# A change to a kernel

A Trainium2 kernel in Tile. Each change is traced through the code before it is run; then its result is given, and at the end why.

## The inputs

From the reference program:

~~~python
D_MODEL = 1024
BATCH = 1
SEQ = 512
DEPTH = 1
CTX_LEN = 256
GRID_W = 64
MIX_WIDTH = 2 * D_MODEL
SSD_DINNER = MIX_WIDTH // 2
SSD_HEADDIM = 64
SSD_HEADS = SSD_DINNER // SSD_HEADDIM
SSD_GROUPS = 2
SSD_STATE = 64
SSD_CHUNK = 128
SSD_CONV_CH = SSD_DINNER + 2 * SSD_GROUPS * SSD_STATE
GDN_WIDTH = MIX_WIDTH - SSD_DINNER
GDN_HEADDIM = 128
GDN_HEADS = GDN_WIDTH // GDN_HEADDIM
GDN_CHUNK = 64
GDN_CONV_CH = 3 * GDN_WIDTH
CONV_K = 5
N_DIR = 2
D_FF = 4 * D_MODEL
EPS = 1e-6
IN_SIZES = (SSD_DINNER, SSD_CONV_CH, N_DIR * SSD_HEADS, GDN_CONV_CH, GDN_WIDTH, N_DIR * GDN_HEADS, N_DIR * GDN_HEADS)
IN_DIM = sum(IN_SIZES)
kernel_name = 'hybrid_ssd_gdn_dit_block'
_first_inputs = setup_inputs
_narrow_inputs = setup_inputs
~~~

The reference program's inputs, by name, type and shape:

~~~text
x: float32 [1, 512, 1024]
c: float32 [1, 1024]
ctx: float32 [1, 256, 1024]
c_ctx: float32 [1024]
w_mod: float32 [1, 1024, 6144]
b_mod: float32 [1, 6144]
norm1_g: float32 [1, 1024]
w_in: float32 [1, 1024, 6464]
ssd_conv_w: float32 [1, 5, 1280]
ssd_conv_b: float32 [1, 1280]
ssd_dt_bias: float32 [1, 2, 16]
ssd_A_log: float32 [1, 2, 16]
ssd_D: float32 [1, 16]
ssd_norm_g: float32 [1, 1024]
gdn_conv_w: float32 [1, 5, 3072]
gdn_dt_bias: float32 [1, 2, 8]
gdn_A_log: float32 [1, 2, 8]
gdn_norm_g: float32 [1, 128]
w_out: float32 [1, 2048, 1024]
norm2_g: float32 [1, 1024]
w_mlp1: float32 [1, 1024, 4096]
w_mlp2: float32 [1, 4096, 1024]
final_g: float32 [1024]
~~~

## The kernel

This version passes the check below. Parts that the changes do not touch are left out, as marked.

~~~python
from contextlib import ExitStack
import concourse.bass as bass
import concourse.tile as tile
from concourse import mybir
from concourse.masks import make_identity
from concourse._compat import with_exitstack
F32 = mybir.dt.float32
F32R = mybir.dt.float32r
AF = mybir.ActivationFunctionType
ALU = mybir.AluOpType
PSUM = bass.MemoryType.PSUM
DRAM = bass.MemoryType.DRAM
P = 128
DM = 1024
KB = DM // P
LAT = 512
CTX = 256
TOK = LAT + CTX
NCH = TOK // P
NLC = LAT // P
ROW = 64
FF = 4096
EPS = 1e-6
NEG = -1.0e30
C_Z, C_X, C_B, C_C, C_DT, C_Q, C_K, C_V, C_G, C_A, C_BE = (
    0, 1024, 2048, 2176, 2304, 2336, 3360, 4384, 5408, 6432, 6448)
FWD = [4, 5, 0, 1, 2, 3]
BWD = [5, 4, 3, 2, 1, 0]
# ... lines 29 to 34 left out
):
    nc = tc.nc
    ACT, DVE, POOL, PE, SP = nc.scalar, nc.vector, nc.gpsimd, nc.tensor, nc.sync
    if dbg is None:
        dbg = lambda name, ap: None
    def pool(name, bufs=1, side=None, space=None, rw=None):
        kw = {}
        if side:
            kw["side"] = side
        if space:
            kw["space"] = space
        if rw:
            kw["reuse_waits"] = rw
        st = ctx.enter_context(ExitStack())
        return st.enter_context(tc.tile_pool(name=name, bufs=bufs, **kw)), st.close
    def mm(o, lhsT, rhs, start=True, stop=True):
        PE.matmul(o, lhsT=lhsT, rhs=rhs, start=start, stop=stop)
    def tr(o, i, n=P):
        PE.transpose(o, i, ident[:n, :n])
    def act(o, i, f, **kw):
        ACT.activation(out=o, in_=i, func=f, **kw)
    def cast(o, i):
        act(o, i, AF.Copy)
    def stt(o, a, s, b, op0, op1, eng=None):
        (eng or DVE).scalar_tensor_tensor(out=o, in0=a, scalar=s, in1=b, op0=op0, op1=op1)
    def tt(o, a, b, op, eng=None):
        (eng or DVE).tensor_tensor(out=o, in0=a, in1=b, op=op)
    def ts(o, a, s1, op0, s2=None, op1=None):
        kw = {} if op1 is None else {"op1": op1}
        DVE.tensor_scalar(out=o, in0=a, scalar1=s1, scalar2=s2, op0=op0, **kw)
    def vcopy(o, i):
        DVE.tensor_copy(out=o, in_=i)
    def recip(o, i):
        DVE.reciprocal(out=o, in_=i)
    def dma(o, i):
        SP.dma_start(out=o, in_=i)
    def bcast(ap, shape):
        return ap.to_broadcast(shape)
# ... lines 73 to 75 left out
    cp, _ = pool("const")
    wp, _ = pool("wpipe")
    dp, _ = pool("dram", space=DRAM)
# ... lines 79 to 82 left out
    def mxt(shape, name, pl=None, tag="mx"):
        return (pl or mx).tile(shape, F32, tag=tag, name=name)
    ident = cp.tile([P, P], F32, name="ident")
    make_identity(nc, ident)
    triU = cp.tile([P, P], F32, name="triU")
    triL = cp.tile([P, P], F32, name="triL")
    ones = cp.tile([P, P], F32, name="ones")
    onesg = cp.tile([P, P], F32, name="onesg")
    epst = cp.tile([P, 2], F32, name="epst")
# ... lines 92 to 95 left out
    for t_, pat, cm_ in ((triU, 1, -1), (triL, -1, 1)):
        POOL.memset(t_, 1.0)
        POOL.affine_select(out=t_, in_=t_, pattern=[[pat, P]], compare_op=ALU.is_ge, fill=0.0, base=0, channel_multiplier=cm_)
    POOL.memset(ones, 1.0)
    POOL.memset(onesg, 1.0 / 512)
    rowsD = dp.tile([64, TOK], F32, name="rowsD")
    yD = [dp.tile([2, P, LAT], F32, name=f"yD{kp}") for kp in range(8)]
    xcD = dp.tile([8, P, LAT], F32, name="xcD")
    rsD = dp.tile([2, LAT], F32, name="rsD")
    gD = dp.tile([4, DM], F32, name="gD")
    zD = dp.tile([8, P, LAT], F32, name="zD")
    kvD = dp.tile([8, 3, P, TOK], F32, name="kvD")
    qgD = dp.tile([8, 2, P, LAT], F32, name="qgD")
    mD = dp.tile([8, P, 2, LAT], F32, name="mD")
    invF = dp.tile([4, 2, P, 12 * P], F32, name="invF")
    blkD = dp.tile([4, 48, 1024], F32, name="blkD")
    invD = dp.tile([4, 2, 2, 48, 1024], F32, name="invD")
    sbD = dp.tile([4, P, TOK], F32, name="sbD")
    xkD = dp.tile([8, P, NCH, P], F32, name="xkD")
    vcol = cp.tile([P, 99], F32, name="vcol")
    scw = cp.tile([P, 50], F32, name="scw")
    gcw = cp.tile([P, 120], F32, name="gcw")
    hcb = cp.tile([P, 10], F32, name="hcb")
    sil = cp.tile([P, 2, KB], F32, name="sil")
    modc = cp.tile([P, 16, 2], F32, name="modc")
    Gc = cp.tile([P, KB, 2], F32, name="Gc")
    dcol = cp.tile([P, 8], F32, name="dcol")
    hggt = cp.tile([P, 1], F32, name="hggt")
    hgg = hggt[:, 0:1]
    hH = hp.tile([P, KB, TOK], F32R, name="hH")
    hL = hp.tile([P, KB, TOK], F32R, name="hL")
    V_B, V_N1, V_N2, V_SG, V_GG, V_CB = 0, 48, 56, 64, 72, 73
    class Weights:
        def __init__(self, order):
            self.order, self.st, self.hl = order, {}, {}
        def load(self, i):
            if i >= len(self.order) or i in self.st:
                return
            src, name = self.order[i]
            st = wp.tile([P, 1024], F32, tag="st", bufs=2, name=f"st_{name}")
            if callable(src):
                src(st)
            else:
                n = src.shape[1]
                dma(st.rearrange("p (k n) -> p k n", n=n), src.rearrange("(k p) n -> p k n", p=P))
            self.st[i] = st
        def split(self, i, half, leng=None):
            if i >= len(self.order):
                return
            self.load(i)
            name = self.order[i][1]
            if half == 0:
                self.hl[i] = (wp.tile([P, 1024], F32R, tag="wH", bufs=2, name=f"wH_{name}"),
                              wp.tile([P, 1024], F32R, tag="wL", bufs=2, name=f"wL_{name}"))
            H, L = self.hl[i]
            c_ = slice(512 * half, 512 * half + 512)
            cast(H[:, c_], self.st[i][:, c_])
            tt(L[:, c_], self.st[i][:, c_], H[:, c_].bitcast(F32), ALU.subtract, leng or POOL)
    def small_src(st):
        v = st.rearrange("p (k n) -> p k n", n=P)
        POOL.memset(st, 0.0)
        wv = w_in2.rearrange("(k p) n -> p k n", p=P)
        for d in range(2):
            dma(v[:, :, 32 * d:32 * d + 16], wv[:, :, C_DT + 16 * d:C_DT + 16 * d + 16])
            dma(v[:, :, 32 * d + 16:32 * d + 24], wv[:, :, C_A + 8 * d:C_A + 8 * d + 8])
        dma(v[:, :, 64:80], wv[:, :, C_BE:C_BE + 16])
    def wcols(c0):
        return w_in2[:, c0:c0 + P]
    s0, close_s0 = pool("stage0")
    wm = {i: s0.tile([P, KB, 512], F32, tag="wm", bufs=3, name=f"wm{i}") for i in (0, 2, 1, 3)}
    xs = s0.tile([P, 4, DM], F32, name="xs")
    cs = s0.tile([P, 2, DM], F32, name="cs")
    vrow = s0.tile([P, P], F32, name="vrow")
    crow = s0.tile([50, P], F32, name="crow")
    grow = s0.tile([120, P], F32, name="grow")
# ... lines 171 to 187 left out
    for hh in range(2):
# ... lines 189 to 198 left out
    chalf = s0.tile([P, 16], F32, name="chalf")
    cth0 = s0.tile([P, 16], F32, name="cth0")
# ... lines 201 to 203 left out
    ss0 = s0.tile([P, 6], F32, name="ss0")
    rs0 = s0.tile([P, 6], F32, name="rs0")
    junk = s0.tile([P, DM], F32, name="junk")
    xT = s0.tile([P, KB, TOK], F32, name="xT")
    src6 = [xs[:, i, :] for i in range(4)] + [cs[:, i, :] for i in range(2)]
    def xnorm():
        for i in range(6):
            act(junk, src6[i], AF.Square, accum_out=ss0[:, i:i + 1])
        act(rs0, ss0, AF.Sqrt, scale=1.0 / DM, bias=eps_c)
        recip(rs0, rs0)
        for i in range(6):
            ts(src6[i], src6[i], rs0[:, i:i + 1], ALU.mult)
    def xtrans(k):
        pa = mxt([P, LAT], f"xtp{k}", m0)
        pb = mxt([P, CTX], f"xtq{k}", m0)
        for i in range(4):
            tr(pa[:, i * P:(i + 1) * P], xs[:, i, k * P:(k + 1) * P])
        for i in range(2):
            tr(pb[:, i * P:(i + 1) * P], cs[:, i, k * P:(k + 1) * P])
        cast(xT[:, k, 0:LAT], pa)
        vcopy(xT[:, k, LAT:], pb)
    def hmod(k):
        for (a, b, s) in ((0, LAT, 0), (LAT, TOK, 1)):
            ts(xT[:, k, a:b], xT[:, k, a:b], Gc[:, k, s:s + 1], ALU.mult, modc[:, k, s:s + 1], ALU.add)
        cast(hH[:, k, :], xT[:, k, :])
        tt(hL[:, k, :], xT[:, k, :], hH[:, k, :].bitcast(F32), ALU.subtract)
    def modrow(j):
        mp = mxt([2, 512], f"mp{j}", m0)
        for k in range(KB):
            mm(mp, sil[:, :, k], wm[j][:, k, :], k == 0, k == KB - 1)
        mrow = s0.tile([2, 512], F32, tag="mrow", bufs=2, name=f"mrow{j}")
        cast(mrow, mp)
        return mrow
    def modcol(j, mrow):
        mt = mxt([P, 4, 2], f"mt{j}", m0)
        for q in range(4):
            tr(mt[:, q, :], mrow[:, q * P:(q + 1) * P], 2)
        tt(modc[:, 4 * j:4 * j + 4, :], mt, bcast(vcol[:, V_B + 4 * j:V_B + 4 * j + 4].unsqueeze(2), [P, 4, 2]), ALU.add)
        if j >= 2:
            q0 = 4 * (j - 2)
            stt(Gc[:, q0:q0 + 4, :], modc[:, 8 + q0:12 + q0, :], 1.0,
                bcast(vcol[:, V_N1 + q0:V_N1 + q0 + 4].unsqueeze(2), [P, 4, 2]), ALU.add, ALU.mult)
# ... lines 246 to 263 left out
    sm = cp.tile([P, 4], F32, name="sm")
# ... lines 265 to 274 left out
    gcol = cp.tile([P, NCH, 64], F32, name="gcol")
    bc = cp.tile([P, NCH, 64], F32, name="bc")
    wst = cp.tile([P, NCH, 64], F32, name="wst")
    dec = cp.tile([P, NCH, 64], F32, name="dec")
    eg = cp.tile([P, NCH, 64], F32, name="eg")
    dcat = cp.tile([P, 5, 16], F32, name="dcat")
    r2 = cp.tile([P, 8, NCH], F32, name="r2")
    nr2 = cp.tile([P, 8, NCH], F32, name="nr2")
    nrin = cp.tile([P, 8, NCH], F32, name="nrin")
    nber = cp.tile([P, 8, 2, NCH], F32, name="nber")
    rowsV = rowsD.rearrange("(d h) t -> h d t", d=2)
    cv, close_cv = pool("conv", side="right", rw="tile")
    items = [("sm", small_src, True)]
    def item(n_, i):
        c0 = {"k": C_K, "v": C_V, "q": C_Q, "g": C_G, "x": C_X, "z": C_Z}[n_]
        items.append((f"{n_}{i}", wcols(c0 + P * i), n_ in "kvx"))
# ... lines 291 to 301 left out
    W = Weights([(src, name) for name, src, _ in items])
    posts = {}
    pos = [0]
# ... lines 305 to 308 left out
    def proj():
        i = pos[0]
        pos[0] += 1
        name, _, cx = items[i]
        W.split(i + 1, 0)
        W.split(i + 1, 1)
        W.load(i + 2)
        H, L = W.hl.pop(i)
        Hv = H.rearrange("p (k n) -> p k n", n=P)
        Lv = L.rearrange("p (k n) -> p k n", n=P)
        pl = pj.tile([P, LAT], F32, tag="pl", bufs=2, name=f"pl_{name}")
        pc = pj.tile([P, CTX], F32, tag="pc", bufs=1, name=f"pc_{name}") if cx else None
        for ps, a, b in ((pl, 0, LAT), (pc, LAT, TOK)):
            if ps is not None:
                for k in range(KB):
                    for m, (w_, h_) in enumerate(((Hv, hH), (Hv, hL), (Lv, hH))):
                        mm(ps, w_[:, k, :], h_[:, k, a:b], k == 0 and m == 0, k == KB - 1 and m == 2)
        posts[name if name == "sm" else name[0]](name, pl, pc)
    def upto(name):
        while pos[0] < len(items):
            last = items[pos[0]][0] == name
            proj()
            if last:
                break
    def conv(pl, pc, wc, bcol, outl, outc, name):
        y = cv.tile([P, TOK], F32, tag="cy", bufs=2, name=f"cy_{name}")
        th = cv.tile([P, TOK], F32, tag="cth", bufs=1, name=f"cth_{name}")
        kw = dict(scale=wc(2))
        if bcol is not None:
            kw["bias"] = bcol
        parts = [(pl, 0, LAT, outl, ROW)]
        if pc is not None:
            parts.append((pc, LAT, TOK, outc, CTX))
        for (ps, a, b, oo, rw) in parts:
            act(y[:, a:b], ps, AF.Identity, **kw)
            xv = ps.rearrange("p (r w) -> p r w", w=rw)
            yv = y[:, a:b].rearrange("p (r w) -> p r w", w=rw)
            for t in (0, 1, 3, 4):
                d = t - 2
                lo, hi = max(0, -d), rw - max(0, d)
                stt(yv[:, :, lo:hi], xv[:, :, lo + d:hi + d], wc(t), yv[:, :, lo:hi], ALU.mult, ALU.add)
            act(th[:, a:b], y[:, a:b], AF.Tanh)
            stt(oo, th[:, a:b], 1.0, y[:, a:b], ALU.add, ALU.mult)
    swc = lambda t: (lambda i: scw[:, 10 * i + t:10 * i + t + 1])
    gwc = lambda t: (lambda i: gcw[:, 24 * i + t:24 * i + t + 1])
    def split6(t0, t1, n):
        return t0[:, n * P:(n + 1) * P] if n < NLC else t1[:, (n - NLC) * P:(n - NLC + 1) * P]
    def chunks(ap):
        return ap.rearrange("p (n j) -> p n j", j=P)
    def post_sm(name, pl, pc):
        R = 80
        T = {n_: cv.tile([R, TOK], F32, tag=tg, bufs=2, name=n_)
# ... lines 361 to 379 left out
        gT = cv.tile([P, NCH, 64], F32, tag="w2", bufs=2, name="gT")
        lT = cv.tile([P, NCH, R], F32, tag="w2", bufs=2, name="lT")
# ... lines 382 to 412 left out
        for s in range(1, 5):
            vcopy(dcat[0:64, s, :], dec[0:64, FWD[s], 0:16])
            vcopy(dcat[64:128, s, :], dec[64:128, BWD[s], 32:48])
    def tokmajor(src, name):
        t0 = mxt([P, LAT], f"{name}t0")
        t1 = mxt([P, CTX], f"{name}t1")
        for n in range(NCH):
            tr(split6(t0, t1, n), src[:, n * P:(n + 1) * P])
        return t0, t1
    box_bc = {}
    def post_B(name, pl, pc):
        BT = cv.tile([P, TOK], F32, tag="BT", bufs=1, name="BT")
        box_bc["B"] = BT
        conv(pl, pc, swc(8), hcb[:, 8:9], BT[:, 0:LAT], BT[:, LAT:], "B")
        Bt_ = cv.tile([P, NCH, P], F32, tag="tokm", bufs=2, name="Btok")
        t0, t1 = tokmajor(BT, "B")
        cast(Bt_[:, 0:NLC, :], chunks(t0))
        vcopy(Bt_[:, NLC:, :], chunks(t1))
        dma(sbD[0], Bt_.rearrange("p n j -> p (n j)"))
    def post_C(name, pl, pc):
        CT = cv.tile([P, LAT], F32, tag="w2", bufs=2, name="CT")
        conv(pl, None, swc(9), hcb[:, 9:10], CT, None, "C")
        for g in range(2):
            q = slice(64 * g, 64 * g + 64)
            sp_ = mxt([P, NLC, P], f"Sp{g}")
            for n in range(NLC):
                mm(sp_[:, n, :], box_bc["B"][q, n * P:(n + 1) * P], CT[q, n * P:(n + 1) * P])
            ss = cv.tile([P, LAT], F32, tag="w2", bufs=2, name=f"Ss{g}")
            cast(ss, sp_.rearrange("p n i -> p (n i)"))
            dma(sbD[1 + g, :, 0:LAT], ss)
        dma(sbD[3, :, 0:LAT], CT)
    def post_x(name, pl, pc):
        ct = int(name[1:])
        xT_ = cv.tile([P, TOK], F32, tag="vT", bufs=2, name=f"xT{ct}")
        conv(pl, pc, swc(ct), hcb[:, ct:ct + 1], xT_[:, 0:LAT], xT_[:, LAT:], name)
        xt = cv.tile([P, NCH, P], F32, tag="tokm", bufs=2, name=f"xt{ct}")
        dma(xcD[ct], xT_[:, 0:LAT])
        t0, t1 = tokmajor(xT_, name)
        cast(xt[:, 0:NLC, :], chunks(t0))
        cast(xt[:, NLC:, :], chunks(t1))
        dma(xkD[ct], xt)
    kTs = {}
    def post_k(name, pl, pc):
        h = int(name[1:])
        kT = kTs[h] = cv.tile([P, TOK], F32, tag="kT", bufs=4, name=f"kT{h}")
        conv(pl, pc, gwc(8 + h), None, kT[:, 0:LAT], kT[:, LAT:], name)
        dma(kvD[h, 2], kT)
        kt = cv.tile([P, NCH, P], F32, tag="tokm", bufs=2, name=f"kt{h}")
        jk = cv.tile([P, P], F32, tag="jk", bufs=1, name=f"jk{h}")
        t0, t1 = tokmajor(kT, name)
        for n in range(NCH):
            act(jk, split6(t0, t1, n), AF.Square, accum_out=r2[:, h, n:n + 1])
        cast(kt[:, 0:NLC, :], chunks(t0))
        cast(kt[:, NLC:, :], chunks(t1))
        dma(kvD[h, 0], kt.rearrange("p n j -> p (n j)"))
        if h % 2 == 0:
            return
        hs = slice(h - 1, h + 1)
        ts(r2[:, hs, :], r2[:, hs, :], EPS, ALU.add)
        act(nrin[:, hs, :], r2[:, hs, :], AF.Sqrt)
        ts(nrin[:, hs, :], nrin[:, hs, :], -1.0, ALU.mult)
        recip(nr2[:, hs, :], r2[:, hs, :])
        ts(nr2[:, hs, :], nr2[:, hs, :], -1.0, ALU.mult)
        for h_ in (h - 1, h):
            for d in range(2):
                tt(nber[:, h_, d, :], wst[:, :, 32 * d + 16 + h_], nr2[:, h_, :], ALU.mult)
    def post_v(name, pl, pc):
        h = int(name[1:])
        vT = cv.tile([P, TOK], F32, tag="vT", bufs=2, name=f"vT{h}")
        conv(pl, pc, gwc(16 + h), None, vT[:, 0:LAT], vT[:, LAT:], name)
        vt = cv.tile([P, NCH, P], F32, tag="tokm", bufs=2, name=f"vt{h}")
        t0, t1 = tokmajor(vT, name)
        for n in range(NCH):
            act(vt[:, n, :], split6(t0, t1, n), AF.Copy, scale=nrin[:, h, n:n + 1])
        dma(kvD[h, 1], vt.rearrange("p n j -> p (n j)"))
    def post_q(name, pl, pc):
        h = int(name[1:])
        qT = cv.tile([P, LAT], F32, tag="w2", bufs=2, name=f"qT{h}")
        conv(pl, None, gwc(h), None, qT, None, name)
        dma(qgD[h, 0], qT)
    def gate(name, pl, dst):
        th = (zc if name[0] == "z" else cv).tile([P, LAT], F32, tag="w2", bufs=2, name=f"th_{name}")
        act(th, pl, AF.Tanh, scale=0.5)
        stt(th, th, 1.0, pl, ALU.add, ALU.mult)
        dma(dst, th)
    posts.update(sm=post_sm, B=post_B, C=post_C, x=post_x, k=post_k, v=post_v, q=post_q,
                 g=lambda name, pl, pc: gate(name, pl, qgD[int(name[1:]), 1]),
                 z=lambda name, pl, pc: gate(name, pl, zD[int(name[1:])]))
    def evac(o, i, eng):
        (cast if eng is ACT else vcopy)(o, i)
    def masked(rw, n):
        for d_, pat, cm_ in ((0, 1, -1), (1, -1, 1)):
            POOL.affine_select(out=rw[:, d_], in_=rw[:, d_], pattern=[[0, n], [pat, P]], compare_op=ALU.is_ge, fill=NEG,
                               base=0, channel_multiplier=cm_)
    iv, close_iv = pool("inv", rw="tile")
    ip, close_ip = pool("invp", space=PSUM, rw="tile")
    kqt = lambda shape, name: ip.tile(shape, F32, tag="kq", bufs=1, name=name)
    zzt = lambda shape, name: ip.tile(shape, F32, tag="zz", bufs=2, name=name)
    ND = iv.tile([112, 32, 32], F32, name="ND")
    YD = iv.tile([112, 32, 32], F32, name="YD")
    TD = iv.tile([112, 256], F32, name="TD")
    Yf = iv.tile([P, 12, P], F32, name="Yf")
    Yb = iv.tile([P, 12, P], F32, name="Yb")
    X = iv.tile([P, 12, 96], F32, name="X")
    POOL.memset(ND, 0.0)
    POOL.memset(YD, 0.0)
    POOL.memset(X, 0.0)
    POOL.memset(Yf, 0.0)
    POOL.memset(Yb, 0.0)
    NDf = ND.rearrange("p j i -> p (j i)")
    YDf = YD.rearrange("p j i -> p (j i)")
    def inverse(b):
        hs = [2 * b, 2 * b + 1]
        At = iv.tile([P, 2, NCH, P], F32, tag="At", bufs=2, name=f"At{b}")
        for hh, h in enumerate(hs):
            rwL = iv.tile([P, 2, NLC, P], F32, tag="rwL", bufs=2, name=f"rwL{h}")
            rwC = iv.tile([P, 2, 2, P], F32, tag="rwC", bufs=2, name=f"rwC{h}")
            dma(rwL.rearrange("p d n i -> p d (n i)"), rowsV[16 + h, :, 0:LAT].partition_broadcast(P))
            dma(rwC.rearrange("p d n i -> p d (n i)"), rowsV[16 + h, :, LAT:TOK].partition_broadcast(P))
            qT = iv.tile([P, LAT], F32, tag="qT", bufs=2, name=f"qTr{h}")
            dma(qT, qgD[h, 0])
            masked(rwL, NLC)
            masked(rwC, 2)
            for d in range(2):
# ... lines 537 to 541 left out
            for n0, n1 in ((0, NLC), (NLC, NCH)):
# ... lines 543 to 553 left out
            dma(mD[h], rwL.rearrange("p d n i -> p d (n i)"))
# ... lines 555 to 560 left out
        vcopy(ND[64:112], YD[64:112].rearrange("p j i -> p i j"))
        POOL.affine_select(out=YD, in_=ND, pattern=[[-1, 32], [1, 32]], compare_op=ALU.is_ge, fill=0.0, base=-1, channel_multiplier=0)
# ... lines 563 to 568 left out
        vcopy(ND, YD.rearrange("p j i -> p i j"))
# ... lines 570 to 572 left out
        def blk(v, d):
            return invD[b, v, d].rearrange("(c b) (j i) -> b j c i", b=4, i=32)
# ... lines 575 to 584 left out
        z1 = zzt([P, 12, 32], f"z1_{b}")
# ... lines 586 to 592 left out
        Z1 = iv.tile([P, 12, 32], F32, tag="Z", bufs=1, name=f"Z1_{b}")
# ... lines 594 to 610 left out
        Z2 = iv.tile([P, 12, 64], F32, tag="Z", bufs=1, name=f"Z2_{b}")
# ... lines 612 to 626 left out
        for d, y in ((0, Yf), (1, Yb)):
            dma(invF[b, d], y.rearrange("p c i -> p (c i)"))
    proj()
    for b in range(4):
        upto(f"q{2 * b + 1}")
        inverse(b)
    upto("g7")
# ... lines 634 to 637 left out
    sxt = lambda shape, name: sx.tile(shape, F32, tag="sx", name=name)
    def scan_load(b):
        hs = [2 * b, 2 * b + 1]
        Y = [gd.tile([P, 12, P], F32, tag=f"Y{d}", bufs=1, name=f"Ys{b}_{d}") for d in range(2)]
        for d in range(2):
            dma(Y[d].rearrange("p c i -> p (c i)"), invF[b, d])
        kT = gd.tile([P, 2, TOK], F32, tag="kT", bufs=1, name=f"kTs{b}")
        kt = gd.tile([P, 2, NCH, P], F32, tag="kt", bufs=1, name=f"ktr{b}")
        vt = gd.tile([P, 2, NCH, P], F32, tag="vt", bufs=1, name=f"vtr{b}")
        M = gd.tile([P, 2, 2, NLC, P], F32, tag="M", bufs=1, name=f"M{b}")
        qT = gd.tile([P, 2, LAT], F32, tag="qT", bufs=1, name=f"qTs{b}")
        for hh, h in enumerate(hs):
            dma(vt[:, hh].rearrange("p n j -> p (n j)"), kvD[h, 1])
            dma(kT[:, hh], kvD[h, 2])
            dma(kt[:, hh].rearrange("p n j -> p (n j)"), kvD[h, 0])
        for hh, h in enumerate(hs):
            dma(M[:, hh].rearrange("p d n i -> p d (n i)"), mD[h])
            dma(qT[:, hh], qgD[h, 0])
        return Y, kT, kt, vt, M, qT
    def scan(b):
        hs = [2 * b, 2 * b + 1]
        Y, kT, kt, vt, M, qT = scan_load(b)
        oT = gd.tile([P, 2, NLC, P], F32, tag="oT", bufs=1, name=f"oT{b}")
        S = {}
        seen = set()
        chains = [(hh, h, d, (FWD, BWD)[d]) for hh, h in enumerate(hs) for d in range(2)]
        for s in range(6):
            rr, pps, vns, pvs = {}, {}, {}, {}
            for i, (hh, h, d, seq) in enumerate(chains):
# ... lines 667 to 672 left out
                rr[i] = gd.tile([P, P], F32, tag="r", bufs=4, name=f"r{h}_{d}_{s}")
                stt(rr[i], ks, eg[:, n, 32 * d + 16 + h:32 * d + 17 + h], vt[:, hh, n, :], ALU.mult, ALU.add)
            for i, (hh, h, d, seq) in enumerate(chains):
# ... lines 676 to 678 left out
                if s < 5:
                    vns[i] = gd.tile([P, P], F32, tag="vn", bufs=4, name=f"vn{h}_{d}_{s}")
                    act(vns[i], pp, AF.Copy, scale=nber[:, h, d, n:n + 1])
                if n < NLC:
                    pvs[i] = gd.tile([P, P], F32, tag="pv", bufs=4, name=f"pv{h}_{d}_{s}")
                    act(pvs[i], pp, AF.Copy, scale=nr2[:, h, n:n + 1])
            old = dict(S)
            if s < 5:
                for i, (hh, h, d, seq) in enumerate(chains):
# ... lines 688 to 690 left out
                    S[i] = gd.tile([P, P], F32, tag=f"S{i}", bufs=2, name=f"S{h}_{d}_{s}")
# ... lines 692 to 709 left out
            yield
        ss = gd.tile([P, 2, NLC], F32, tag="ss", bufs=2, name=f"ss{b}")
        qq = sxt([P, 2, NLC], f"qq{b}")
        for hh, h in enumerate(hs):
            q2 = qT[:, hh]
            tt(q2, q2, q2, ALU.mult, POOL)
            for n in range(NLC):
                jo = gd.tile([P, P], F32, tag="jo", bufs=1, name=f"jo{h}")
# ... lines 718 to 720 left out
        act(ss, ss, AF.Sqrt, bias=epq_c)
        recip(ss, ss)
        for hh, h in enumerate(hs):
            for n in range(NLC):
                act(oT[:, hh, n, :], oT[:, hh, n, :], AF.Copy, scale=ss[:, hh, n:n + 1])
            sg = gd.tile([P, LAT], F32, tag="sg", bufs=2, name=f"sgr{h}")
# ... lines 727 to 731 left out
            dma(yD[4 + b][hh], sg)
        yield
    md, close_md = pool("mods", side="right", rw="tile")
    def mods():
        for idx in range(2, 6):
            for hf in range(2):
                c0 = idx * DM + 512 * hf
                a = md.tile([P, 512], F32, tag="macc", bufs=1, name=f"macc{idx}_{hf}")
                br = md.tile([1, 512], F32, tag="br", bufs=1, name=f"br{idx}_{hf}")
                dma(br, b_mod[:, c0:c0 + 512])
                for k in range(KB):
                    w = md.tile([P, 512], F32, tag="mw", bufs=2, name=f"mw{idx}_{hf}_{k}")
                    dma(w, w_md[P * k:P * k + P, c0:c0 + 512])
                    if k == 0:
                        ts(a, w, sil[:, 0, 0:1], ALU.mult)
                    else:
                        stt(a, w, sil[:, 0, k:k + 1], a, ALU.mult, ALU.add)
                ps = mxt([1, 512], f"mrp{idx}_{hf}")
                mm(ps, ones[:, 0:1], a)
                tt(br, ps, br, ALU.add)
                dma(gD[idx - 2:idx - 1, 512 * hf:512 * hf + 512], br)
                yield
    MG = mods()
    for b in range(2):
        for _ in scan(b):
            next(MG, None)
        upto("x3" if b == 0 else "x7")
    for _ in MG:
        pass
# ... lines 761 to 763 left out
    sd, close_sd = pool("ssd", side="right", rw="tile")
    syt = lambda shape, name: mxt(shape, name)
    def ssd_consts():
        Bt = sd.tile([P, NCH, P], F32, name="Bt")
        Sg = sd.tile([P, 2, NLC, P], F32, name="Sg")
        CC = sd.tile([P, 2, LAT], F32, name="CC")
        dma(Bt.rearrange("p n j -> p (n j)"), sbD[0])
        for g in range(2):
            dma(Sg[:, g].rearrange("p n i -> p (n i)"), sbD[1 + g, :, 0:LAT])
            for dd in range(2):
                dma(CC[64 * dd:64 * dd + 64, g, :], sbD[3, 64 * g:64 * g + 64, 0:LAT])
        return Bt, Sg, CC
    def ssd():
        Bt, Sg, CC = ssd_consts()
        for ct in range(8):
            g, t = divmod(ct, 4)
            xt = sd.tile([P, NCH, P], F32, tag="xt", bufs=2, name=f"xtr{ct}")
            dma(xt, xkD[ct])
            sz = sd.tile([P, LAT], F32, tag="sz", bufs=2, name=f"szr{ct}")
            dma(sz, zD[ct])
            xr = sd.tile([P, LAT], F32, tag="xr", bufs=2, name=f"xr{ct}")
            dma(xr, xcD[ct])
            heads = []
            for hh in range(2):
                h = 2 * ct + hh
                rw = sd.tile([P, 2, NLC, P], F32, tag="rw", bufs=2, name=f"rw{h}")
                dma(rw.rearrange("p d n i -> p d (n i)"), rowsV[h, :, 0:LAT].partition_broadcast(P))
                er = sd.tile([P, LAT], F32, tag="er", bufs=2, name=f"er{h}")
                for dd in range(2):
                    dma(er[64 * dd:64 * dd + 64, :], rowsV[h, dd, 0:LAT].partition_broadcast(64))
                masked(rw, NLC)
# ... lines 795 to 799 left out
                Mt = sd.tile([P, NLC, P], F32, tag="Mt", bufs=2, name=f"Mt{h}")
# ... lines 801 to 804 left out
            for dd in range(2):
                x_ = sd.tile([P, NCH, 2, 64], F32, tag="xw", bufs=2, name=f"xw{ct}_{dd}")
# ... lines 807 to 816 left out
            hs_ = sd.tile([P, 5, P], F32, tag="hs", bufs=1, name=f"hs{ct}")
            HG = sd.tile([P, NLC, P], F32, tag="HG", bufs=2, name=f"HG{ct}")
# ... lines 819 to 835 left out
            dma(yD[ct // 2][ct % 2], sz)
            if t == 0:
                sqa = sd.tile([P, LAT], F32, tag="sqa", bufs=1, name=f"sqa{g}")
# ... lines 839 to 842 left out
            if t == 3:
# ... lines 844 to 847 left out
                dma(rsD[g:g + 1], sqa[0:1])
            yield
    SS = ssd()
    for b in (2, 3):
        for i, _ in enumerate(scan(b)):
            if i % 2:
                next(SS, None)
            if i % 2 == 0:
                proj()
    for _ in SS:
        pass
# ... lines 859 to 865 left out
    mx, _ = pool("mx2", bufs=4, space=PSUM, rw="tile")
    yg, close_yg = pool("yG", side="right", rw="tile")
    ys, close_ys = pool("yS", side="right", rw="tile")
    accp, _ = pool("acc", bufs=1, side="right", space=PSUM, rw="tile")
    tl, _ = pool("tail", rw="tile")
    tw, close_tw = pool("tail2", rw="tile")
    KO = [4, 5, 6, 7, 0, 1, 2, 3]
# ... lines 873 to 886 left out
    W = Weights(order)
# ... lines 888 to 891 left out
    x2 = tl.tile([P, 4, DM], F32, name="x2")
    g1r = tw.tile([P, DM], F32, name="g1r")
    g2r = tl.tile([P, DM], F32, name="g2r")
    fgr = tl.tile([P, DM], F32, name="fgr")
    rsz = ys.tile([P, 2, LAT], F32, name="rsz")
    yHLs = {kp: [(ys if kp < 4 else yg).tile([P, 2, LAT], F32R, name=f"y{hl}{kp}") for hl in "HL"] for kp in range(8)}
    yHL = []
    for kp in KO:
        st = yg.tile([P, 2, LAT], F32, tag="yst", bufs=3, name=f"yst{kp}")
# ... lines 901 to 914 left out
    mod2 = cp.tile([P, 16], F32, name="mod2")
    G2 = cp.tile([P, KB], F32, name="G2")
# ... lines 917 to 921 left out
    def use(key, parts):
        i = place[key]
        HL = W.hl.pop(i)
        for j, p in enumerate(parts(*HL)):
            p()
            if j == 0:
                W.split(i + 1, 0)
            if j == 1:
                W.split(i + 1, 1)
                W.load(i + 2)
    def sweep(key, hf, lhs, acc, post):
        for kp in range(8):
            def parts(H, L, kp=kp):
                def one(t):
                    ts_ = slice(t * P, t * P + P)
                    for e in range(2):
                        k = 2 * kp + e
                        aH, aL = lhs(k)
                        c_ = slice(512 * e, 512 * e + 512)
                        mm(acc[t], aH[:, ts_], H[:, c_], k == 0, False)
                        mm(acc[t], aH[:, ts_], L[:, c_], False, False)
                        mm(acc[t], aL[:, ts_], H[:, c_], False, k == 15)
                    if kp == 7:
                        post(t)
                return [lambda t=t: one(t) for t in range(4)]
            use(key + (kp,), parts)
    def resid(acc, hf, grow):
        def f(t):
            tmp = tl.tile([P, 512], F32, tag="rtmp", bufs=2, name="rtmp")
            c_ = slice(512 * hf, 512 * hf + 512)
            tt(tmp, acc[t], grow[:, c_], ALU.mult)
            tt(x2[:, t, c_], x2[:, t, c_], tmp, ALU.add)
        return f
    def accs(kind, name):
        if kind:
            return [mx.tile([P, 512], F32, tag="mx", name=f"{name}{t}") for t in range(4)]
        return [accp.tile([P, 512], F32, tag=f"acc{t}", name=f"{name}{t}") for t in range(4)]
    st2 = tl.tile([P, 8], F32, name="st2")
    xns = {}
    def rms_cols(t, o):
        jk = tl.tile([P, DM], F32, tag="xn", bufs=1, name="jk2")
        act(jk, x2[:, t, :], AF.Square, accum_out=st2[:, o + t:o + t + 1])
        act(st2[:, o + t:o + t + 1], st2[:, o + t:o + t + 1], AF.Sqrt, scale=1.0 / DM, bias=eps_c)
        recip(st2[:, o + t:o + t + 1], st2[:, o + t:o + t + 1])
# ... lines 966 to 972 left out
    def post_wo(t):
        r1(t)
        rms_cols(t, 0)
        xns[t] = tl.tile([P, DM], F32, tag="xn2", bufs=4, name=f"xn{t}")
        ts(xns[t], x2[:, t, :], st2[:, t:t + 1], ALU.mult)
# ... lines 978 to 982 left out
    h2, _ = pool("h2", side="right", rw="tile")
    h2H = h2.tile([P, KB, LAT], F32R, name="h2H")
    h2L = h2.tile([P, KB, LAT], F32R, name="h2L")
    def h2T(tp):
        for k in range(KB):
            ps = mxt([P, 256], f"h2p{tp}_{k}")
            for e in range(2):
                tr(ps[:, e * P:(e + 1) * P], xns[2 * tp + e][:, k * P:(k + 1) * P])
            hf_ = tl.tile([P, 256], F32, tag="h2f", bufs=3, name="h2f")
            act(hf_, ps, AF.Identity, scale=G2[:, k:k + 1], bias=mod2[:, k:k + 1])
            t_ = slice(256 * tp, 256 * tp + 256)
            vcopy(h2H[:, k, t_], hf_)
            tt(h2L[:, k, t_], hf_, h2H[:, k, t_].bitcast(F32), ALU.subtract)
    aHL = {}
    def mlp1(f, cols=((0, LAT),), between=None):
        def parts(H, L):
            ps = mxt([P, LAT], f"m1p{f}")
            def ks(k0, k1, a, b):
                for k in range(k0, k1):
                    wH_, wL_ = H[:, P * k:P * k + P], L[:, P * k:P * k + P]
                    mm(ps[:, a:b], wH_, h2H[:, k, a:b], k == 0, False)
                    mm(ps[:, a:b], wH_, h2L[:, k, a:b], False, False)
                    mm(ps[:, a:b], wL_, h2H[:, k, a:b], False, k == KB - 1)
            def fin():
                rl = tl.tile([P, LAT], F32, tag="rl", bufs=2, name=f"rl{f}")
                act(rl, ps, AF.Relu)
                tt(rl, rl, rl, ALU.mult)
                aH = h2.tile([P, LAT], F32R, tag="aH", bufs=16, name=f"aH{f}")
                aL = h2.tile([P, LAT], F32R, tag="aL", bufs=16, name=f"aL{f}")
                cast(aH, rl)
                tt(aL, rl, aH.bitcast(F32), ALU.subtract)
                aHL[f] = (aH, aL)
# ... lines 1015 to 1021 left out
    for fh in range(2):
        for f in range(16 * fh, 16 * fh + 16):
            mlp1(f, ((0, 256), (256, 512)) if f == 0 else ((0, LAT),))
        for hf in range(2):
# ... lines 1026 to 1028 left out
            def post(t, rs_=rs_, last=last):
                rs_(t)
                if last:
                    rms_cols(t, 4)
                    ot = tl.tile([P, DM], F32, tag="xn2", bufs=4, name=f"ot{t}")
                    stt(ot, x2[:, t, :], st2[:, 4 + t:5 + t], fgr, ALU.mult, ALU.mult)
                    dma(out[0, t * P:(t + 1) * P, :], ot)
            sweep(("m2", fh, hf), hf, lambda k: aHL[16 * fh + k], am, post)
_INS = ['x', 'c', 'ctx', 'c_ctx', 'w_mod', 'b_mod', 'norm1_g', 'w_in', 'ssd_conv_w', 'ssd_conv_b',
        'ssd_dt_bias', 'ssd_A_log', 'ssd_D', 'ssd_norm_g', 'gdn_conv_w', 'gdn_dt_bias', 'gdn_A_log',
        'gdn_norm_g', 'w_out', 'norm2_g', 'w_mlp1', 'w_mlp2', 'final_g']
_OUTS = [((1, 512, 1024), 'float32')]
def kernel(**inputs):
# ... lines 1042 to 1048 left out
    for name in _INS:
        a = _np.ascontiguousarray(inputs[name])
        arrays[f"in_{name}_dram"] = a
        args.append(nc.dram_tensor(f"in_{name}_dram", a.shape, _mybir.dt.from_np(a.dtype), kind="ExternalInput").ap())
    for i, (shape, dtype) in enumerate(_OUTS):
        dt = _mybir.dt.from_np(_np.dtype(dtype))
        args.append(nc.dram_tensor(f"out_{i}_dram", shape, dt, kind="ExternalOutput").ap())
# ... lines 1056 to 1061 left out
~~~

## The check

Each version is built for the chip and then run in the instruction-level simulator with its race detector on. The run must end, and the outputs must be finite and agree with the reference within bounds. A version can fail by a data race, a semaphore race, a deadlock, NaN or inf, wrong values, a read of memory that it has not written, or a refusal by the build. The simulator fills memory that was never written with NaN and refuses most reads of bytes that still belong to an earlier tile. Tile gives a tile its slot at its first write; tiles of one tag take their slots in the order in which the code first writes them, while other ready work may be reordered; a deadlock over slots is found when the kernel is built. The race detector takes semaphore waits and drains, with what follows from them, as order. Queue order serves between TensorE's matmuls and transposes, except in the row-tile case below; on another engine it does not order a compute instruction's write after an earlier compute instruction's read, whatever the distance. It also counts as data races, when nothing orders them, two engines on one PSUM bank and 32-partition quadrant, reads included; two matmuls from different row tiles of one tiling mode into one bank and quadrant; and two Pool instructions in which different Q7 cores both read or both write the same 16 partitions, the cores being counted from each operand's start partition. A wait on an engine's compute instruction covers its earlier compute instructions. Most reads of SBUF or PSUM bytes last written under another tensor's name are refused, padding included.

## Change 1, to the kernel above

~~~diff
--- before.py
+++ after.py
@@ -1,3 +1,4 @@
+import heapq
 from contextlib import ExitStack
 import concourse.bass as bass
 import concourse.tile as tile
@@ -66,8 +67,8 @@
         DVE.tensor_copy(out=o, in_=i)
     def recip(o, i):
         DVE.reciprocal(out=o, in_=i)
-    def dma(o, i):
-        SP.dma_start(out=o, in_=i)
+    def dma(o, i, q=None):
+        (q or SP).dma_start(out=o, in_=i)
     def bcast(ap, shape):
         return ap.to_broadcast(shape)
     x2d = x[0]
@@ -137,7 +138,7 @@
                 src(st)
             else:
                 n = src.shape[1]
-                dma(st.rearrange("p (k n) -> p k n", n=n), src.rearrange("(k p) n -> p k n", p=P))
+                dma(st.rearrange("p (k n) -> p k n", n=n), src.rearrange("(k p) n -> p k n", p=P), ACT)
             self.st[i] = st
         def split(self, i, half, leng=None):
             if i >= len(self.order):
@@ -282,6 +283,7 @@
     nr2 = cp.tile([P, 8, NCH], F32, name="nr2")
     nrin = cp.tile([P, 8, NCH], F32, name="nrin")
     nber = cp.tile([P, 8, 2, NCH], F32, name="nber")
+    RATE, ZRATE, SUB = 1.3, 2.6, 30.0
     rowsV = rowsD.rearrange("(d h) t -> h d t", d=2)
     cv, close_cv = pool("conv", side="right", rw="tile")
     items = [("sm", small_src, True)]
@@ -324,12 +326,45 @@
                     for m, (w_, h_) in enumerate(((Hv, hH), (Hv, hL), (Lv, hH))):
                         mm(ps, w_[:, k, :], h_[:, k, a:b], k == 0 and m == 0, k == KB - 1 and m == 2)
         posts[name if name == "sm" else name[0]](name, pl, pc)
-    def upto(name):
-        while pos[0] < len(items):
-            last = items[pos[0]][0] == name
+    plan, now, done = [], [0.0, 0], set()
+    def at(t, fn):
+        heapq.heappush(plan, (t, now[1], fn))
+        now[1] += 1
+    def go(gen, t=None):
+        def one():
+            d = next(gen, None)
+            if d is not None:
+                at(now[0] + d, one)
+        at(now[0] if t is None else t, one)
+    def play(*until):
+        while not all(u in done for u in until):
+            t, _, fn = heapq.heappop(plan)
+            now[0] = max(now[0], t)
+            fn()
+    pend = {}
+    def store(tag, fn, d):
+        box = [fn]
+        pend.setdefault(tag, []).append(box)
+        def run():
+            if box:
+                box.pop()()
+        at(now[0] + d, run)
+    def settle(tag, bufs):
+        q = pend.setdefault(tag, [])
+        while len(q) >= bufs:
+            box = q.pop(0)
+            if box:
+                box.pop()()
+    def stream(names, rate):
+        for i in range(names):
+            name, _, cx = items[pos[0]]
+            while closed(name):
+                yield 1.0
             proj()
-            if last:
-                break
+            done.add(name)
+            yield rate * (7.7 if cx else 5.2)
+    def closed(name):
+        return name in ("k4", "k5", "k6", "k7") and f"kk{int(name[1]) // 2 - 2}" not in done
     def conv(pl, pc, wc, bcol, outl, outc, name):
         y = cv.tile([P, TOK], F32, tag="cy", bufs=2, name=f"cy_{name}")
         th = cv.tile([P, TOK], F32, tag="cth", bufs=1, name=f"cth_{name}")
@@ -424,12 +459,14 @@
         BT = cv.tile([P, TOK], F32, tag="BT", bufs=1, name="BT")
         box_bc["B"] = BT
         conv(pl, pc, swc(8), hcb[:, 8:9], BT[:, 0:LAT], BT[:, LAT:], "B")
+        settle("tokm", 2)
         Bt_ = cv.tile([P, NCH, P], F32, tag="tokm", bufs=2, name="Btok")
         t0, t1 = tokmajor(BT, "B")
         cast(Bt_[:, 0:NLC, :], chunks(t0))
         vcopy(Bt_[:, NLC:, :], chunks(t1))
-        dma(sbD[0], Bt_.rearrange("p n j -> p (n j)"))
+        store("tokm", lambda: dma(sbD[0], Bt_.rearrange("p n j -> p (n j)")), 9)
     def post_C(name, pl, pc):
+        settle("w2", 2)
         CT = cv.tile([P, LAT], F32, tag="w2", bufs=2, name="CT")
         conv(pl, None, swc(9), hcb[:, 9:10], CT, None, "C")
         for g in range(2):
@@ -437,26 +474,29 @@
             sp_ = mxt([P, NLC, P], f"Sp{g}")
             for n in range(NLC):
                 mm(sp_[:, n, :], box_bc["B"][q, n * P:(n + 1) * P], CT[q, n * P:(n + 1) * P])
-            ss = cv.tile([P, LAT], F32, tag="w2", bufs=2, name=f"Ss{g}")
+            ss = cv.tile([P, LAT], F32, tag="Ss", bufs=1, name=f"Ss{g}")
             cast(ss, sp_.rearrange("p n i -> p (n i)"))
             dma(sbD[1 + g, :, 0:LAT], ss)
-        dma(sbD[3, :, 0:LAT], CT)
+        store("w2", lambda: dma(sbD[3, :, 0:LAT], CT), 1)
     def post_x(name, pl, pc):
         ct = int(name[1:])
+        settle("vT", 2)
+        settle("tokm", 2)
         xT_ = cv.tile([P, TOK], F32, tag="vT", bufs=2, name=f"xT{ct}")
         conv(pl, pc, swc(ct), hcb[:, ct:ct + 1], xT_[:, 0:LAT], xT_[:, LAT:], name)
         xt = cv.tile([P, NCH, P], F32, tag="tokm", bufs=2, name=f"xt{ct}")
-        dma(xcD[ct], xT_[:, 0:LAT])
+        store("vT", lambda: dma(xcD[ct], xT_[:, 0:LAT]), 7)
         t0, t1 = tokmajor(xT_, name)
         cast(xt[:, 0:NLC, :], chunks(t0))
         cast(xt[:, NLC:, :], chunks(t1))
-        dma(xkD[ct], xt)
+        store("tokm", lambda: dma(xkD[ct], xt), 9)
     kTs = {}
     def post_k(name, pl, pc):
         h = int(name[1:])
         kT = kTs[h] = cv.tile([P, TOK], F32, tag="kT", bufs=4, name=f"kT{h}")
         conv(pl, pc, gwc(8 + h), None, kT[:, 0:LAT], kT[:, LAT:], name)
-        dma(kvD[h, 2], kT)
+        at(now[0] + 7, lambda: dma(kvD[h, 2], kT))
+        settle("tokm", 2)
         kt = cv.tile([P, NCH, P], F32, tag="tokm", bufs=2, name=f"kt{h}")
         jk = cv.tile([P, P], F32, tag="jk", bufs=1, name=f"jk{h}")
         t0, t1 = tokmajor(kT, name)
@@ -464,7 +504,7 @@
             act(jk, split6(t0, t1, n), AF.Square, accum_out=r2[:, h, n:n + 1])
         cast(kt[:, 0:NLC, :], chunks(t0))
         cast(kt[:, NLC:, :], chunks(t1))
-        dma(kvD[h, 0], kt.rearrange("p n j -> p (n j)"))
+        store("tokm", lambda: dma(kvD[h, 0], kt.rearrange("p n j -> p (n j)")), 9)
         if h % 2 == 0:
             return
         hs = slice(h - 1, h + 1)
@@ -478,23 +518,28 @@
                 tt(nber[:, h_, d, :], wst[:, :, 32 * d + 16 + h_], nr2[:, h_, :], ALU.mult)
     def post_v(name, pl, pc):
         h = int(name[1:])
+        settle("vT", 2)
+        settle("tokm", 2)
+        store("vT", lambda: None, 0)
         vT = cv.tile([P, TOK], F32, tag="vT", bufs=2, name=f"vT{h}")
         conv(pl, pc, gwc(16 + h), None, vT[:, 0:LAT], vT[:, LAT:], name)
         vt = cv.tile([P, NCH, P], F32, tag="tokm", bufs=2, name=f"vt{h}")
         t0, t1 = tokmajor(vT, name)
         for n in range(NCH):
             act(vt[:, n, :], split6(t0, t1, n), AF.Copy, scale=nrin[:, h, n:n + 1])
-        dma(kvD[h, 1], vt.rearrange("p n j -> p (n j)"))
+        store("tokm", lambda: dma(kvD[h, 1], vt.rearrange("p n j -> p (n j)")), 9)
     def post_q(name, pl, pc):
         h = int(name[1:])
+        settle("w2", 2)
         qT = cv.tile([P, LAT], F32, tag="w2", bufs=2, name=f"qT{h}")
         conv(pl, None, gwc(h), None, qT, None, name)
-        dma(qgD[h, 0], qT)
+        store("w2", lambda: dma(qgD[h, 0], qT), 6)
     def gate(name, pl, dst):
+        settle("w2", 2)
         th = (zc if name[0] == "z" else cv).tile([P, LAT], F32, tag="w2", bufs=2, name=f"th_{name}")
         act(th, pl, AF.Tanh, scale=0.5)
         stt(th, th, 1.0, pl, ALU.add, ALU.mult)
-        dma(dst, th)
+        store("w2", lambda: dma(dst, th), 4)
     posts.update(sm=post_sm, B=post_B, C=post_C, x=post_x, k=post_k, v=post_v, q=post_q,
                  g=lambda name, pl, pc: gate(name, pl, qgD[int(name[1:]), 1]),
                  z=lambda name, pl, pc: gate(name, pl, zD[int(name[1:])]))
@@ -508,29 +553,36 @@
     ip, close_ip = pool("invp", space=PSUM, rw="tile")
     kqt = lambda shape, name: ip.tile(shape, F32, tag="kq", bufs=1, name=name)
     zzt = lambda shape, name: ip.tile(shape, F32, tag="zz", bufs=2, name=name)
-    ND = iv.tile([112, 32, 32], F32, name="ND")
-    YD = iv.tile([112, 32, 32], F32, name="YD")
+    NDs = [iv.tile([112, 32, 32], F32, name=f"ND{i}") for i in range(2)]
+    YDs = [iv.tile([112, 32, 32], F32, name=f"YD{i}") for i in range(2)]
     TD = iv.tile([112, 256], F32, name="TD")
     Yf = iv.tile([P, 12, P], F32, name="Yf")
     Yb = iv.tile([P, 12, P], F32, name="Yb")
     X = iv.tile([P, 12, 96], F32, name="X")
-    POOL.memset(ND, 0.0)
-    POOL.memset(YD, 0.0)
+    for t_ in NDs + YDs:
+        POOL.memset(t_, 0.0)
     POOL.memset(X, 0.0)
     POOL.memset(Yf, 0.0)
     POOL.memset(Yb, 0.0)
-    NDf = ND.rearrange("p j i -> p (j i)")
-    YDf = YD.rearrange("p j i -> p (j i)")
+    free = {"sub": 0.0}
     def inverse(b):
         hs = [2 * b, 2 * b + 1]
+        while f"k{2 * b}" not in done or (b > 0 and f"kk{b - 1}" not in done) or (b > 1 and f"z{b - 2}" not in done):
+            yield 1.0
         At = iv.tile([P, 2, NCH, P], F32, tag="At", bufs=2, name=f"At{b}")
+        ND, YD = NDs[b % 2], YDs[b % 2]
+        NDf = ND.rearrange("p j i -> p (j i)")
+        YDf = YD.rearrange("p j i -> p (j i)")
+        rws, qTs = [], []
         for hh, h in enumerate(hs):
             rwL = iv.tile([P, 2, NLC, P], F32, tag="rwL", bufs=2, name=f"rwL{h}")
             rwC = iv.tile([P, 2, 2, P], F32, tag="rwC", bufs=2, name=f"rwC{h}")
             dma(rwL.rearrange("p d n i -> p d (n i)"), rowsV[16 + h, :, 0:LAT].partition_broadcast(P))
             dma(rwC.rearrange("p d n i -> p d (n i)"), rowsV[16 + h, :, LAT:TOK].partition_broadcast(P))
-            qT = iv.tile([P, LAT], F32, tag="qT", bufs=2, name=f"qTr{h}")
-            dma(qT, qgD[h, 0])
+            rws.append((rwL, rwC))
+        yield 3.0
+        for hh, h in enumerate(hs):
+            rwL, rwC = rws[hh]
             masked(rwL, NLC)
             masked(rwC, 2)
             for d in range(2):
@@ -539,6 +591,17 @@
                     act(w, w, AF.Exp, bias=bc[:, n, 32 * d + 16 + h:32 * d + 16 + h + 1])
             tt(At[:, hh, 0:NLC], rwL[:, 0], rwL[:, 1], ALU.add, POOL)
             tt(At[:, hh, NLC:], rwC[:, 0], rwC[:, 1], ALU.add, POOL)
+            yield 3.0
+        while f"q{2 * b + 1}" not in done:
+            yield 1.0
+        yield 7.0
+        for hh, h in enumerate(hs):
+            qT = iv.tile([P, LAT], F32, tag="qT", bufs=2, name=f"qTr{h}")
+            dma(qT, qgD[h, 0])
+            qTs.append(qT)
+        for hh, h in enumerate(hs):
+            rwL, rwC = rws[hh]
+            qT = qTs[hh]
             for n0, n1 in ((0, NLC), (NLC, NCH)):
                 kk = kqt([P, n1 - n0, P], f"kk{n0}_{h}")
                 for n in range(n0, n1):
@@ -551,13 +614,20 @@
                 mm(q0[:, n, :], kTs[h][:, n * P:(n + 1) * P], qT[:, n * P:(n + 1) * P])
             for d in range(2):
                 tt(rwL[:, d], q0, rwL[:, d], ALU.mult)
-            dma(mD[h], rwL.rearrange("p d n i -> p d (n i)"))
+        done.add(f"kk{b}")
+        yield 7.0
+        for hh, h in enumerate(hs):
+            dma(mD[h], rws[hh][0].rearrange("p d n i -> p d (n i)"))
         Av = At.rearrange("p h n i -> p (h n) i")
         bv = blkD[b].rearrange("(c b) (j i) -> b j c i", b=4, i=32)
         for q in range(4):
             dma(bv[q], Av[32 * q:32 * q + 32, :, 32 * q:32 * q + 32])
         dma(NDf[0:48], blkD[b])
         dma(YDf[64:112], blkD[b])
+        yield 4.0
+        while now[0] < free["sub"]:
+            yield 1.0
+        free["sub"] = now[0] + SUB
         vcopy(ND[64:112], YD[64:112].rearrange("p j i -> p i j"))
         POOL.affine_select(out=YD, in_=ND, pattern=[[-1, 32], [1, 32]], compare_op=ALU.is_ge, fill=0.0, base=-1, channel_multiplier=0)
         DVE.memset(YDf[:, 0:1024:33], 1.0)
@@ -566,10 +636,14 @@
             tv = TD[:, 0:j * w].rearrange("p (a c) -> p a c", c=w)
             tt(tv, bcast(YD[:, 0:j, j:j + 1], [112, j, w]), bcast(ND[:, j:j + 1, j + 1:32], [112, j, w]), ALU.mult)
             tt(YD[:, 0:j, j + 1:32], YD[:, 0:j, j + 1:32], tv, ALU.add)
+            yield SUB / 30
         vcopy(ND, YD.rearrange("p j i -> p i j"))
         for v, srcf in ((0, YDf), (1, NDf)):
             for d in range(2):
                 dma(invD[b, v, d], srcf[64 * d:64 * d + 48])
+        if b:
+            while f"z{b - 1}" not in done:
+                yield 1.0
         def blk(v, d):
             return invD[b, v, d].rearrange("(c b) (j i) -> b j c i", b=4, i=32)
         for q in range(4):
@@ -582,6 +656,7 @@
             s = slice(32 * q, 32 * q + 32)
             dma(Yf[s, :, s], blk(0, 0)[q])
             dma(Yb[s, :, s], blk(1, 1)[q])
+        yield 5.0
         z1 = zzt([P, 12, 32], f"z1_{b}")
         sl = lambda q: slice(32 * q, 32 * q + 32)
         xf = {0: slice(0, 32), 2: slice(64, 96)}
@@ -624,13 +699,14 @@
                 mm(y2[hi, c6, :], Z2[lo, cc, :], Yb[lo, cc, lo])
             evac(Yf[lo, 6 * e:6 * e + 6, hi], y2[lo], ACT)
             evac(Yb[hi, 6 * e:6 * e + 6, lo], y2[hi], DVE)
+        yield 20.0
         for d, y in ((0, Yf), (1, Yb)):
             dma(invF[b, d], y.rearrange("p c i -> p (c i)"))
-    proj()
+        done.add(f"z{b}")
+    go(stream(len(items) - 8, RATE))
     for b in range(4):
-        upto(f"q{2 * b + 1}")
-        inverse(b)
-    upto("g7")
+        go(inverse(b))
+    play("z3")
     close_ip()
     close_iv()
     gd, close_gd = pool("gdn", rw="tile")
@@ -657,6 +733,7 @@
     def scan(b):
         hs = [2 * b, 2 * b + 1]
         Y, kT, kt, vt, M, qT = scan_load(b)
+        yield 8.0
         oT = gd.tile([P, 2, NLC, P], F32, tag="oT", bufs=1, name=f"oT{b}")
         S = {}
         seen = set()
@@ -707,7 +784,7 @@
                     seen.add((hh, n))
                     cast(od, op[:, 0])
                 stt(od, op[:, 1], eg[:, n, 32 * d + 16 + h:32 * d + 17 + h], od, ALU.mult, ALU.add)
-            yield
+            yield 5.5
         ss = gd.tile([P, 2, NLC], F32, tag="ss", bufs=2, name=f"ss{b}")
         qq = sxt([P, 2, NLC], f"qq{b}")
         for hh, h in enumerate(hs):
@@ -729,8 +806,9 @@
             for n in range(NLC):
                 tr(yt[:, n * P:(n + 1) * P], oT[:, hh, n, :])
             stt(sg, yt, hgg, sg, ALU.mult, ALU.mult)
-            dma(yD[4 + b][hh], sg)
-        yield
+            at(now[0] + 6, lambda hh=hh, sg=sg: dma(yD[4 + b][hh], sg))
+        yield 6.5
+        done.add(f"scan{b}")
     md, close_md = pool("mods", side="right", rw="tile")
     def mods():
         for idx in range(2, 6):
@@ -742,6 +820,7 @@
                 for k in range(KB):
                     w = md.tile([P, 512], F32, tag="mw", bufs=2, name=f"mw{idx}_{hf}_{k}")
                     dma(w, w_md[P * k:P * k + P, c0:c0 + 512])
+                    yield 1.2
                     if k == 0:
                         ts(a, w, sil[:, 0, 0:1], ALU.mult)
                     else:
@@ -749,15 +828,19 @@
                 ps = mxt([1, 512], f"mrp{idx}_{hf}")
                 mm(ps, ones[:, 0:1], a)
                 tt(br, ps, br, ALU.add)
+                yield 3.0
                 dma(gD[idx - 2:idx - 1, 512 * hf:512 * hf + 512], br)
-                yield
-    MG = mods()
-    for b in range(2):
-        for _ in scan(b):
-            next(MG, None)
-        upto("x3" if b == 0 else "x7")
-    for _ in MG:
-        pass
+        done.add("mods")
+    def scans(bs):
+        for b in bs:
+            yield from scan(b)
+    go(mods())
+    go(scans((0, 1)))
+    play("scan1", "x7", "mods")
+    while plan and any(box for q in pend.values() for box in q):
+        t, _, fn = heapq.heappop(plan)
+        now[0] = max(now[0], t)
+        fn()
     close_md()
     close_cv()
     zc, close_zc = pool("zc", side="right", rw="tile")
@@ -780,9 +863,11 @@
             xt = sd.tile([P, NCH, P], F32, tag="xt", bufs=2, name=f"xtr{ct}")
             dma(xt, xkD[ct])
             sz = sd.tile([P, LAT], F32, tag="sz", bufs=2, name=f"szr{ct}")
-            dma(sz, zD[ct])
             xr = sd.tile([P, LAT], F32, tag="xr", bufs=2, name=f"xr{ct}")
             dma(xr, xcD[ct])
+            while f"z{ct}" not in done:
+                yield 1.0
+            dma(sz, zD[ct])
             heads = []
             for hh in range(2):
                 h = 2 * ct + hh
@@ -791,6 +876,7 @@
                 er = sd.tile([P, LAT], F32, tag="er", bufs=2, name=f"er{h}")
                 for dd in range(2):
                     dma(er[64 * dd:64 * dd + 64, :], rowsV[h, dd, 0:LAT].partition_broadcast(64))
+                yield 2.0
                 masked(rw, NLC)
                 act(er, er, AF.Exp)
                 for dd in range(2):
@@ -833,7 +919,7 @@
                     mm(o, HG[:, n, c_], er[:, n * P:(n + 1) * P], False, True)
             stt(xr, xr, dcol[:, ct:ct + 1], yp, ALU.mult, ALU.add)
             stt(sz, xr, 0.5, sz, ALU.mult, ALU.mult)
-            dma(yD[ct // 2][ct % 2], sz)
+            at(now[0] + 5, lambda ct=ct, sz=sz: dma(yD[ct // 2][ct % 2], sz))
             if t == 0:
                 sqa = sd.tile([P, LAT], F32, tag="sqa", bufs=1, name=f"sqa{g}")
                 act(sqa, sz, AF.Square)
@@ -845,17 +931,17 @@
                 mm(stp, onesg[:, 0:1], sqa)
                 act(sqa[0:1], stp, AF.Sqrt, bias=eps_c[0:1])
                 recip(sqa[0:1], sqa[0:1])
-                dma(rsD[g:g + 1], sqa[0:1])
-            yield
-    SS = ssd()
-    for b in (2, 3):
-        for i, _ in enumerate(scan(b)):
-            if i % 2:
-                next(SS, None)
-            if i % 2 == 0:
-                proj()
-    for _ in SS:
-        pass
+                at(now[0] + 6, lambda g=g, sqa=sqa: dma(rsD[g:g + 1], sqa[0:1]))
+            yield 6.5
+        done.add("ssd")
+    go(scans((2, 3)))
+    go(stream(8, ZRATE))
+    go(ssd(), now[0] + 4)
+    play("scan3", "ssd", "z7")
+    while plan:
+        t, _, fn = heapq.heappop(plan)
+        now[0] = max(now[0], t)
+        fn()
     close_sd()
     close_zc()
     close_h()
~~~

### Trace

1. The hunks, in order.
   - `heapq` import. `dma` gains `q`. Weight loads move to the ACT queue (tag `st`, 2 bufs).
   - `RATE, ZRATE, SUB = 1.3, 2.6, 30.0`.
   - `upto` is replaced by a build-time event heap: `at`, `go`, `play`, `store`, `settle`, `stream`, `closed`.
   - post_B/C/x/k/v/q and `gate`: stores to sbD, xcD, xkD, kvD, qgD, zD are emitted later (tags `tokm`, `w2`, `vT`). `Ss` gets its own tag with 1 buf.
   - `inverse` becomes a generator; ND and YD are doubled; mD and invF stores are delayed.
   - `scan`, `mods` and `ssd` yield delays; yD and rsD stores go through `at`.
   - `ssd` loads sz after polling `done` for `z{ct}`. The drivers are rewritten.

2. Weight loads on ACT. ACT may issue plain DMAs; the Trainium skill's DMA page lists ACT with SP as hardware-generated. Each load is a same-dtype F32 copy into `st`. The slot for item i+2 was last read by item i's splits, emitted earlier. This closes.

3. Late stores against tag slots. `settle(tag, 2)` pops boxes while `len(q) >= 2` and runs any not yet run. For `tokm`: tile 1 adds box 1, tile 2 adds box 2, and tile 3's `settle` runs box 1 before allocating. Each `tokm` or `vT` tile outside post_sm adds one box (post_v adds an empty one), so the count matches the slots. For `w2`, CT, qT and th add one each, Ss has left the tag, and gT/lT add none but are released in post_sm. No late read outlives its slot here.

4. kT, 4 bufs. k4 reuses k0's slot; `closed("k4")` holds until kk0. kk0 needs q1, then `yield 7.0`; k1's store falls 7 after k1, and k1 comes before q1 if the item list (left out) keeps it there, as the old `upto` driver required. The store is emitted first.

5. rwL, 2 bufs. `done.add(f"kk{b}")` precedes `yield 7.0` and the mD store, so inverse(b+1) may trace its rwL load before that store. Is that a cycle? The new load needs the old tile released; release needs the mD DMA; that DMA needs only the `tt` on rwL[:, d]. Nothing in that chain needs the new rwL, and other ready work may be reordered. No cycle is shown.

6. qgD. q1 at time T enters `done`; its store is due at T+6 or earlier by `settle`. inverse sees q1 at T or later, then `yield 7.0`, so its load is traced no earlier than T+7. Write first, read second.

7. ND/YD by `b % 2`: inverse(2) starts only after z0. TD is shared, but each trip writes and reads it without a yield between. X, Yf and Yb are reloaded only after `z{b-1}`, set after the invF stores. All are F32 tiles memset up front through `NDs + YDs`.

8. Pool ends. `play("z3")` leaves all inverse work traced. yD stores at +6 precede `yield 6.5` and `done.add(f"scan{b}")`. The loop before `close_cv` runs every pending box, so xcD and xkD are written before `ssd` starts. In `mods` the gD store precedes `done.add("mods")`.

9. Space: ND/YD add 8 KiB and Ss 2 KiB per partition. Pools and post_sm tiles are partly left out, so no exact total can be formed.

10. zD, the question: is the store of z{ct} always traced before the sz load? The writer is `store("w2", lambda: dma(dst, th), 4)` in `gate`, due 4 units after the projection. The flag is set by `proj()` followed directly by `done.add(name)` in `stream`, so it goes up when the store is scheduled, not when it is emitted. The reader is:
   `while f"z{ct}" not in done: yield 1.0` and then `dma(sz, zD[ct])`.

11. First trip, with the driver starting at time N. `go(scans((2, 3)))` pushes (N, s). `go(stream(8, ZRATE))` pushes (N, s+1). `go(ssd(), now[0] + 4)` pushes (N+4, s+2). All three happen before `play`.
   - Pop s: scan(2) loads and pushes N+8.
   - Pop s+1: stream projects z0. `gate` calls `settle("w2", 2)`, which runs at most older boxes, then `store` pushes (N+4, s+4); `done` gains z0; stream's next turn is N + 2.6·5.2 = N+13.52.
   - At N+4 two entries tie, and the heap compares the second field: s+2 is smaller than s+4, so `ssd` pops first.
   - `ssd` runs `ssd_consts()` (no yield), loads xt and xr, finds z0 in `done`, and traces `dma(sz, zD[0])`. The z0 store is popped afterwards.

12. Could something emit the z0 store earlier? `settle("w2", 2)` next runs in z1's `gate`, at N+13.52. Entries left over from the earlier driver do not call z0's box. Could zD have been written before? Its only writer is the `z` gate, and the z items are the last 8, excluded by `stream(len(items) - 8, RATE)`. So at the traced read no write of zD exists.

13. A middle trip. Counting the printed yields, `ssd` reaches ct=1 at N+4+2+2+6.5 = N+14.5; z1 is in `done` since N+13.52, and its store is due at N+17.52. The next `settle` is at N+27.04. zD[1] is read too early too, unless left-out lines of `ssd` yield more. For ct=7 the same poll sees z7 at most about 1 after its flag, with no later gate to settle it, so its store also comes after the read if `ssd` was already waiting.

14. Does Tile repair this? It derives order from traced accesses: a load followed by a store is a write after a read, so the semaphores make the store wait for the load. The reversal is fixed, not racy. The load takes bytes of zD that nothing has written, on every schedule.

15. Other delayed DRAM traffic after this: yD at +5 and rsD at +6 precede `yield 6.5`, and `while plan:` drains the rest before the tail reads yD and rsD. Those close.

16. Weighing. The rwL lead costs waiting only. The zD reversal is certain from the tie at N+4, needs no hidden line for ct=0, and is met in the ssd phase. The expected first failure is a read of never-written DRAM; if that were let through, NaN from the fill would flow through `stt(sz, xr, 0.5, sz, ...)` into yD, the lesser alternative.

Verdict before the run: it reads memory that it has not written, or goes out of bounds (chance of passing: 4 in 100).

### Result

The version produced NaN or inf.

~~~text
NonfiniteError: zD_105 has 65536 nan elements, 100%
~~~

## Trying a fix

Steps 10 to 13 found it: `zD_105` is zD, and 65536 = 128·512 is one unwritten slab. Step 10 missed a second setter: `inverse` adds `z0` to `z3` too, so those polls never wait. A distinct flag raised when the store is emitted mends every slab.

~~~diff
--- before.py
+++ after.py
@@ -540,5 +540,5 @@
         act(th, pl, AF.Tanh, scale=0.5)
         stt(th, th, 1.0, pl, ALU.add, ALU.mult)
-        store("w2", lambda: dma(dst, th), 4)
+        store("w2", lambda: (dma(dst, th), done.add(f"st_{name}")), 4)
     posts.update(sm=post_sm, B=post_B, C=post_C, x=post_x, k=post_k, v=post_v, q=post_q,
                  g=lambda name, pl, pc: gate(name, pl, qgD[int(name[1:]), 1]),
@@ -866,5 +866,5 @@
             xr = sd.tile([P, LAT], F32, tag="xr", bufs=2, name=f"xr{ct}")
             dma(xr, xcD[ct])
-            while f"z{ct}" not in done:
+            while f"st_{ct}" not in done and f"st_z{ct}" not in done:
                 yield 1.0
             dma(sz, zD[ct])
~~~

The load of zD is now traced only after its store, whether the heap or `settle` emitted it, so Tile orders write before read. Each store box remains in the plan, so every poll ends. No tile or byte is added. Tracing of `ssd` shifts against `scan` and `proj`, which could bring out a slot deadlock or a fault in the left-out tail; the earlier build makes both unlikely. Chance of passing: 85 in 100.

The patched version passed the check.

The run confirms that polling a flag set when the store is issued cures the fault; the patched version was not run on a chip. The clause `f"st_{ct}" not in done` does nothing, since the keys read `st_z0` and so on. The patch keeps every store deferred; it only traces the load of sz, and the rest of that `ssd` trip, after the store. The doubly used `z{b}` names remain and want renaming; the loads in `scan_load` still poll no store flag.

## Why change 1 failed

A load must be traced after the store that it reads, since Tile orders accesses as they are traced. So a done-flag that guards a load must mean that the store was issued, or the reader must then wait out the store's delay, as `inverse` does with `yield 7.0` after the `q` flag. Before the change, `gate` issued its store at once, and the driver ran `proj()` for each z before the `next(SS, None)`, or for the last two the loop `for _ in SS`, that loads it.

A chip would meet the same fault: the code fixes the load first, so it reads whatever DRAM held (not run).

The trace in hindsight. The place was right but the kind was not: step 16 put "a read of never-written DRAM" first, with NaN as "the lesser alternative"; the message reports NaN. Steps 10 to 12 decided it, and the load for ct=0 does come before its store.

Step 10 is false for z0 to z3: "The flag is set by `proj()` followed directly by `done.add(name)`", since `inverse` sets them earlier. Step 11's "`done` gains z0" is false for the same reason. Step 7's "memset up front through `NDs + YDs`" holds only for ND and YD: X, Yf and Yb have memsets of their own, and none is printed for TD. Step 13's "z1 is in `done` since N+13.52" is false; it was there before N. By the printed yields ct=2 loads at N+25, before z2 is even projected at N+27.04; step 13 rested on yields of `ssd`, which is partly left out.

The trace did not check that the v and g stores of scans 0 and 1 are issued before `scan_load` and the scan read them: `play("z3")` replaced `upto("g7")`, and those stores are now deferred. The patched version passes, but there the order still rests on the delays and on the item list, which is partly left out. Space stays unsummed in the trace.

To carry over. When stores are deferred behind completion flags, check that each flag is set after the store is issued, or that the reader waits out the store's delay, and that no other producer sets the same key before the store, as `inverse` did with `z0` to `z3`.
